# A change to a kernel

A Trainium2 kernel in raw Bass. Each change is traced through the code before it is run; then its result is given, and at the end why.

## The inputs

From the reference program:

~~~python
D_MODEL = 1024
BATCH = 1
SEQ = 256
DEPTH = 1
MIX_WIDTH = D_MODEL
HEAD_DIM = 64
ATTN_WIDTH = MIX_WIDTH // 2
N_ATTN_HEADS = ATTN_WIDTH // HEAD_DIM
CONV_WIDTH = MIX_WIDTH - ATTN_WIDTH
CONV_GROUPS = 8
CONV_KERNEL = 31
MOBA_BLOCK = 256
MOBA_TOPK = 3
Q_CHUNK = 32
N_BUCKETS = 32
MAX_DISTANCE = 1024
FFN_HIDDEN = 2816
FFN_CONV = 3
EPS = 1e-6
NEG = -1e30
kernel_name = "hymba_moba_conformer_convffn_adaln"
_drawn_inputs = setup_inputs
def setup_inputs(seed: int = 0) -> dict:
    key = jax.random.key(seed)
    ks = jax.random.split(key, 20)
    D, F = D_MODEL, FFN_HIDDEN
    n_in = 3 * ATTN_WIDTH + 2 * CONV_WIDTH
    nrm = jax.random.normal
    f32 = jnp.float32
    return {
        "x": nrm(ks[0], (BATCH, SEQ, D), f32),
        "c": nrm(ks[1], (BATCH, D), f32),
        "rel_bias": 0.5 * nrm(ks[2], (N_ATTN_HEADS, N_BUCKETS), f32),
        "ada_w": 0.5 * D ** -0.5 * nrm(ks[3], (DEPTH, D, 6 * D), f32),
        "ada_b": 0.02 * nrm(ks[4], (DEPTH, 6 * D), f32),
        "norm1_g": 1.0 + 0.05 * nrm(ks[5], (DEPTH, D), f32),
        "w_in": D ** -0.5 * nrm(ks[6], (DEPTH, D, n_in), f32),
        "q_norm_g": 1.0 + 0.05 * nrm(ks[7], (DEPTH, HEAD_DIM), f32),
        "k_norm_g": 1.0 + 0.05 * nrm(ks[8], (DEPTH, HEAD_DIM), f32),
        "conv_dw_w": CONV_KERNEL ** -0.5 * nrm(ks[9], (DEPTH, CONV_KERNEL, CONV_WIDTH), f32),
        "conv_dw_b": 0.02 * nrm(ks[10], (DEPTH, CONV_WIDTH), f32),
        "conv_norm_g": 1.0 + 0.05 * nrm(ks[11], (DEPTH, CONV_WIDTH), f32),
        "conv_norm_b": 0.02 * nrm(ks[12], (DEPTH, CONV_WIDTH), f32),
        "w_out": MIX_WIDTH ** -0.5 * nrm(ks[13], (DEPTH, MIX_WIDTH, D), f32),
        "norm2_g": 1.0 + 0.05 * nrm(ks[14], (DEPTH, D), f32),
        "w_up": D ** -0.5 * nrm(ks[15], (DEPTH, D, 2 * F), f32),
        "ffn_dw_w": FFN_CONV ** -0.5 * nrm(ks[16], (DEPTH, FFN_CONV, 2 * F), f32),
        "ffn_dw_b": 0.02 * nrm(ks[17], (DEPTH, 2 * F), f32),
        "w_down": F ** -0.5 * nrm(ks[18], (DEPTH, F, D), f32),
    }
def setup_inputs(seed=0):
    import zlib
    import numpy as np
    out = dict(_drawn_inputs(seed))
    spreads = {}
    factors = {'rel_bias': 2.933,
     'ada_b': 2.775,
     'norm1_g': 6.585,
     'q_norm_g': 8.0,
     'k_norm_g': 8.0,
     'conv_dw_b': 8.0,
     'conv_norm_g': 7.189,
     'conv_norm_b': 29.733,
     'norm2_g': 3.757,
     'ffn_dw_b': 8.0}
    for name, (base, spread) in spreads.items():
        noise = np.random.default_rng([zlib.crc32(name.encode()), seed]).standard_normal(out[name].shape)
        drawn = base * np.exp(spread * noise) if base else spread * noise
        out[name] = __import__('jax').numpy.asarray(drawn.astype(out[name].dtype))
    for name, factor in factors.items():
        out[name] = (out[name] * factor).astype(out[name].dtype)
    return out
~~~

## The kernel

This version passes the check below. Parts that the changes do not touch are left out, as marked.

~~~python
import math
from contextlib import ExitStack
import numpy as np
import concourse.bass as bass
from concourse import mybir
D_MODEL, SEQ = 1024, 256
HEADS, HEAD_DIM = 8, 64
CONV_TAPS, FFN_TAPS = 31, 3
FFN_HIDDEN = 2816
N_BUCKETS, MAX_DISTANCE = 32, 1024
EPS, NEG = 1e-6, -1e30
P = 128
KT = D_MODEL // P
ST = SEQ // P
CT = D_MODEL // 2 // P
FT = FFN_HIDDEN // P
SLOT = 2048
# ... lines 18 to 25 left out
SHARED_K = 3
FIRST = 2
STREAM = [("ada", 0), ("conv", 0), ("ada", 1), ("ada", 2), ("conv", 1),
# ... lines 29 to 39 left out
OUT_TILES = list(range(KT))
# ... lines 41 to 57 left out
SPLIT = [x for x in STREAM if x[0] != "ada"]
FROM = {x: n for n, x in enumerate(STREAM)}
AT = {x: n for n, x in enumerate(LOADS)}
SP_AT = {x: m for m, x in enumerate(SPLIT)}
POOL_LOW = range(SP_AT["conv", 3], SP_AT["out", 3])
DVE_LOW = [m for m in range(len(SPLIT)) if m not in POOL_LOW]
RAW, PARTS = 6, 3
# ... lines 65 to 67 left out
PIECE = SLOT // 4
COLS = {}
_at = 0
for _name, _n in [("c", KT), ("norm1_g", KT), ("norm2_g", KT), ("sh1_b", KT), ("sc1_b", KT), ("sh2_b", KT),
                  ("sc2_b", KT), ("conv_w", CT * CONV_TAPS), ("conv_b", CT), ("gn_g", CT), ("gn_b", CT),
                  ("ffn_w", 2 * FT * FFN_TAPS), ("ffn_b", 2 * FT), ("q_g", 1), ("k_g", 1)]:
    COLS[_name] = (_at, _n)
    _at += _n
# ... lines 76 to 83 stand in the diff
    nf = np.maximum(d, 1).astype(np.float32)
    large = exact + (np.log(nf / np.float32(exact)) / np.float32(math.log(MAX_DISTANCE / exact))
                     * np.float32(N_BUCKETS - exact)).astype(np.int32)
    b = np.where(d < exact, d, np.minimum(large, N_BUCKETS - 1))
    return [(int(v), int(d[b == v][0]), int(d[b == v][-1])) for v in np.unique(b)]
def hymba_layer(nc, stream, x_t, x_rows, cols_in, ada_b_gates, rel_bias, out):
# ... lines 90 to 94 left out
    with ctx:
        def sb(name, shape, dt=f32):
            return ctx.enter_context(nc.sbuf_tensor(name, shape, dt))
        def sem(name):
            return ctx.enter_context(nc.semaphore(name))
        bank = [ctx.enter_context(nc.psum_tensor(f"bank{i}", [P, 512], f32)) for i in range(8)]
        raw = sb("raw", [P, RAW, SLOT])
        w_hi = sb("w_hi", [P, PARTS, SLOT], f32r)
# ... lines 103 to 109 stand in the diff
        cols = sb("cols", [P, N_COLS])
        silu_c = sb("silu_c", [P, KT])
# ... lines 112 to 121 left out
        from_group = sb("from_group", [48, 8, P], f32r)
# ... lines 123 to 127 left out
        glu_gate = sb("glu_gate", [P, 2, SEQ])
        glu = sb("glu", [P, CT, SEQ + CONV_TAPS - 1])
        conv = sb("conv", [P, CT, SEQ])
# ... lines 131 to 133 left out
        gn_inv = sb("gn_inv", [P, ST, 64])
        qk = sb("qk", [P, CT, 2 * SEQ])
        qk_sq = gate[:, :, :].rearrange("p i (a b) -> p (i a) b", a=2)
        qk_rows = mod_rows
# ... lines 138 to 166 left out
        norm1_copied, norm1_turned, norm1_read, norm1_scale = (
            sem(s) for s in ("norm1_copied", "norm1_turned", "norm1_read", "norm1_scale"))
        qk_rs_hi, gn_rs_hi, groups_ready = sem("qk_rs_hi"), sem("gn_rs_hi"), sem("groups_ready")
        pool_step, ones_ready, consts_ready = sem("pool_step"), sem("ones_ready"), sem("consts_ready")
        ada_used, w_used = sem("ada_used"), sem("w_used")
        lo_pool, lo_shared = sem("lo_pool"), sem("lo_shared")
        hi_piece, lo_piece = sem("hi_piece"), sem("lo_piece")
        hi_done, lo_done = sem("hi_done"), sem("lo_done")
        silu_c_ready, xsq_left, xsq_right, ssq_ready, rms_ready = (
            sem(s) for s in ("silu_c_ready", "xsq_left", "xsq_right", "ssq_ready", "rms_ready"))
        mod_rows_ready, mod_cols_ready = sem("mod_rows_ready"), sem("mod_cols_ready")
        mod_cols_read = sem("mod_cols_read")
        gates_turned, g1_ready, gates_stored, gate2_ready = (
            sem(s) for s in ("gates_turned", "g1_ready", "gates_stored", "gate2_ready"))
        sh2_rows, g2_step, g2_summed, g2_rows = (sem(s) for s in ("sh2_rows", "g2_step", "g2_summed", "g2_rows"))
        xn_full, xn_hi, xn_lo, xn_lo_pool = (sem(s) for s in ("xn_full", "xn_hi", "xn_lo", "xn_lo_pool"))
        sig_ready, glu_ready = sem("sig_ready"), sem("glu_ready")
        first_tap, tap = sem("first_tap"), sem("tap")
        qk_raw, qk_sq_ready, qk_ssq, qk_rows_out, qk_rows_turned, qk_std, qk_inverted, qk_turned, qk_rs, qk_bc, qk_normed = (
            sem(s) for s in ("qk_raw", "qk_sq_ready", "qk_ssq", "qk_rows_out", "qk_rows_turned", "qk_std", "qk_inverted", "qk_turned", "qk_rs", "qk_bc", "qk_normed"))
        v_ready, rinv_ready, xhat_ready, mixed = sem("v_ready"), sem("rinv_ready"), sem("xhat_ready"), sem("mixed")
        scores, biased, exped, inverted, weighed, turned, turned_copied, attended, att_hi, att_lo = (
            sem(s) for s in ("scores", "biased", "exped", "inverted", "weighed", "turned", "turned_copied", "attended",
                             "att_hi", "att_lo"))
# ... lines 191 to 197 stand in the diff
        tap2, tap1, tap0, gated, hidden, hid_hi_ready, hid_lo_ready, down_done = (
            sem(s) for s in ("tap2", "tap1", "tap0", "gated", "hidden", "hid_hi_ready", "hid_lo_ready", "down_done"))
        out_part, out_ready, out_left, stored = sem("out_part"), sem("out_ready"), sem("out_left"), sem("stored")
        def col(name, i=0):
            a, _ = COLS[name]
            return cols[:, a + i:a + i + 1]
# ... lines 204 to 206 left out
        def slot(kind, i):
            return raw[:, AT[kind, i] % RAW, :]
        def arrived(eng, kind, i):
            eng.wait_ge(raw_ready[AT[kind, i] % RAW], ARRIVED[kind, i])
        def low_made(eng, m):
            if m in POOL_LOW:
                eng.wait_ge(lo_pool, POOL_LOW.index(m) + 1)
# ... lines 214 to 217 left out
        def conv_sum(j):
            return bank[CONV_BANK[j // 2]][:, (j % 2) * SEQ:(j % 2) * SEQ + SEQ]
# ... lines 220 to 222 left out
        OUT_AT = ((4, 0), (4, 1), (3, 0), (3, 1), (2, 0), (2, 1), (7, 0), (6, 0))
# ... lines 224 to 226 left out
        def out_sum(n):
            b, half = OUT_AT[n]
            return bank[b][:, half * SEQ:half * SEQ + SEQ]
# ... lines 230 to 273 left out
        def _(pool):
# ... lines 275 to 312 left out
            for k in range(POOL_LOWS):
# ... lines 314 to 317 left out
                nc.gpsimd.tensor_tensor(act_lo[:, k, :], xmod[:, k, :], act_hi[:, k, :].bitcast(f32),
                                        ALU.subtract).then_inc(xn_lo_pool, 1)
# ... lines 320 to 322 left out
            def split_lo(m, pieces):
                pool.wait_ge(hi_done, m + 1)
                arrived(pool, *SPLIT[m])
                pool.wait_ge(w_used, m - PARTS + 1)
                split_lo_pieces(m, 0, SLOT, SLOT // pieces).then_inc(lo_pool, 1)
            def split_lo_pieces(m, begin, end, n):
                for a in range(begin, end, n):
                    last = nc.gpsimd.tensor_tensor(w_lo[:, m % PARTS, a:a + n], slot(*SPLIT[m])[:, a:a + n],
                                                   w_hi[:, m % PARTS, a:a + n].bitcast(f32), ALU.subtract)
                return last
            def gn_square(g):
# ... lines 334 to 351 stand in the diff
            pool.wait_ge(weighed, 4)
            split_lo_pieces(out2, 0, SLOT // 2, SLOT // 8)
            pool.wait_ge(hi_done, out2 + 1)
            pool.wait_ge(weighed, 6)
            split_lo_pieces(out2, SLOT // 2, SLOT, SLOT // 8).then_inc(lo_pool, 1)
            for n in range(1, 5):
# ... lines 358 to 360 left out
                nc.gpsimd.tensor_tensor(xmod[:, 0, :], xmod[:, 0, :], xmod[:, n, :], ALU.add).then_inc(x2_sum, 1)
# ... lines 362 to 364 left out
            pool.wait_ge(qk_ssq, 1)
# ... lines 366 to 373 left out
        def _(act):
            def split_hi(m):
                if m >= len(SPLIT):
                    return
                arrived(act, *SPLIT[m])
                if m >= PARTS:
                    act.wait_ge(w_used, m - PARTS + 1)
                nc.scalar.activation(w_hi[:, m % PARTS, :], slot(*SPLIT[m]), ACT.Copy).then_inc(hi_done, 1)
            def split_hi_half(m, half):
                cut = slice(half * D_MODEL, (half + 1) * D_MODEL)
                arrived(act, *SPLIT[m])
                act.wait_ge(w_used, m - PARTS + 1)
                last = nc.scalar.activation(w_hi[:, m % PARTS, cut], slot(*SPLIT[m])[:, cut], ACT.Copy)
                if half == 1:
                    last.then_inc(hi_done, 1)
                elif m == out2:
                    last.then_inc(hi_half, 1)
# ... lines 391 to 394 left out
            act.wait_ge(cols_ready, 16)
            nc.scalar.activation(silu_c[:, :], cols_of("c"), ACT.Silu).then_inc(silu_c_ready, 1)
# ... lines 397 to 402 stand in the diff
                act.wait_ge(ada_used, k + 1)
                if k >= 2:
                    act.wait_ge(norm1_turned, k - 1)
                nc.scalar.activation(mod_rows[:, (k % 2) * 2 * P:(k % 2 + 1) * 2 * P], bank[2 + k % 2][:, 0:2 * P],
                                     ACT.Copy).then_inc(norm1_copied, 1)
            act.wait_ge(ssq_ready, 1)
            nc.scalar.activation(rms[:, :], bank[7][:, 0:SEQ], ACT.Sqrt, scale=1.0 / D_MODEL,
                                 bias=eps[:, :]).then_inc(rms_ready, 1)
            def xn_high(k):
                act.wait_ge(xhat_ready, k + 1)
                act.wait_ge(norm1_scale, k + 1)
                nc.scalar.activation(act_hi[:, k, :], xt[:, k, :], ACT.Identity, scale=scale[:, 0, k:k + 1],
                                     bias=shift[:, 0, k:k + 1]).then_inc(xn_hi, 1)
            def split_hi_first(m):
# ... lines 417 to 422 stand in the diff
                if k == 3:
# ... lines 424 to 439 stand in the diff
            def qk_raw_out(j):
                act.wait_ge(w_used, SP_AT["qk", j] + 1)
                nc.scalar.activation(qk[:, j, :], bank[j % 2][:, :], ACT.Copy).then_inc(qk_raw, 1)
                nc.scalar.activation(qk_sq[:, j, :], bank[j % 2][:, :], ACT.Square).then_inc(qk_sq_ready, 1)
            def after(m):
                kind, i = SPLIT[m]
                if kind == "conv":
                    conv_gate(i)
                elif kind == "qk":
# ... lines 449 to 468 stand in the diff
                    act.wait_ge(biased, n + 1)
                    nc.scalar.activation(prob[:, h % 2, a:b], prob[:, h % 2, a:b], ACT.Exp, scale=-1.0, bias=npeak[:, n:n + 1],
                                         accum_out=total[:, n:n + 1]).then_inc(exped, 1)
            def turn_copy(h):
                act.wait_ge(turned, h + 1)
                if h >= 2:
                    act.wait_ge(attended, h // 2)
                nc.scalar.activation(prob_t[:, h % 2, :], bank[h % 2][:, 0:384], ACT.Copy).then_inc(turned_copied, 1)
            def att_hi_part(j):
                act.wait_ge(attended, j + 1)
                nc.scalar.activation(act_hi[:, j, :], bank[5][:, 0:SEQ], ACT.Copy).then_inc(att_hi, 1)
            def gn_rows():
                act.wait_ge(gn_ssq, 1)
                nc.scalar.activation(qk_rows[:, 0:SEQ], bank[6][:, 0:SEQ], ACT.Copy).then_inc(gn_rows_out, 1)
# ... lines 483 to 487 left out
            def sh2_rows_out():
                act.wait_ge(ada_used, 2 * KT)
                act.wait_ge(glu_ready, CT)
                nc.scalar.activation(gate_rows1[64:, :], bank[2][64:, :], ACT.Copy).then_inc(sh2_rows, 1)
            def mod_rows_out():
                act.wait_ge(ada_used, 2 * KT + KT // 2)
                nc.scalar.activation(mod_rows[:, :], bank[7][:, :], ACT.Copy).then_inc(mod_rows_ready, 1)
            def gn_swish(j):
                act.wait_ge(gn_scaled, j + 1)
                nc.scalar.activation(xmod[:, CT + j, :], conv[:, j, :], ACT.Silu, bias=col("gn_b", j)).then_inc(gn_silu, 1)
            def v_out():
                act.wait_ge(w_used, SP_AT["v", 1] + 1)
# ... lines 500 to 510 stand in the diff
            exps(0)
            exps(1)
            turn_copy(0)
            turn_copy(1)
# ... lines 515 to 544 stand in the diff
            for n in range(KT):
                act.wait_ge(x2_cols, n + 1)
                nc.scalar.activation(xmod[:, n, :], xt[:, n, :], ACT.Square).then_inc(x2_sq, 1)
            act.wait_ge(x2_ssq, 1)
            nc.scalar.activation(rms2[:, :], bank[5][:, 0:2 * ST:2], ACT.Sqrt, scale=1.0 / D_MODEL,
                                 bias=eps[:, :]).then_inc(x2_std, 1)
            act.wait_ge(x2_rs, 1)
            nc.scalar.activation(diag[:, 1, :], ident[:, :], ACT.Copy, scale=rinv2[:, 1:2]).then_inc(x2_diag_act, 1)
            for k in range(KT):
                act.wait_ge(x2_scaled, k + 1)
                nc.scalar.activation(act_hi[:, k, :], xmod[:, k, :], ACT.Identity, bias=shift[:, 1, k:k + 1]).then_inc(xn2_hi, 1)
            split_hi(SP_AT["up", 2])
            act.wait_ge(x2_turned, 1)
            for i in range(2 * ST):
                nc.scalar.activation(xr[:, i // 2, (i % 2) * 512:(i % 2) * 512 + 512], bank[i][:, :], ACT.Copy).then_inc(x2_rows, 1)
# ... lines 560 to 588 left out
        def _(dve):
            def split_lo(m):
                if m >= len(SPLIT):
                    return
                dve.wait_ge(hi_done, m + 1)
                arrived(dve, *SPLIT[m])
                if m >= PARTS:
                    dve.wait_ge(w_used, m - PARTS + 1)
                nc.vector.tensor_tensor(w_lo[:, m % PARTS, :], slot(*SPLIT[m]), w_hi[:, m % PARTS, :].bitcast(f32),
                                        ALU.subtract).then_inc(lo_done, 1)
# ... lines 599 to 629 left out
            def gate1_shift2_columns():
                dve.wait_ge(gates_turned, 1)
                turned_rows = bank[2][:, :].rearrange("p (j q r) -> p q j r", j=4, q=4)
                nc.vector.tensor_copy(g1[:, :].rearrange("p (q j) -> p q j", q=2), turned_rows[:, 0:2, :, 0]).then_inc(g1_ready, 1)
                nc.vector.tensor_tensor(shift[:, 1, :].rearrange("p (q j) -> p q j", q=2), turned_rows[:, 2:4, :, 0],
                                        cols_of("sh2_b").rearrange("p (q j) -> p q j", q=2), ALU.add).then_inc(mod_cols_read, 1)
            def scale2_columns():
# ... lines 637 to 651 left out
            def g2_products(i):
                arrived(dve, "gate2", i)
                for h in range(2):
# ... lines 655 to 659 left out
                    else:
                        dve.wait_ge(g2_step, k)
                        nc.vector.scalar_tensor_tensor(g2_part, some, silu_c[:, k:k + 1], g2_part, ALU.mult,
                                                       ALU.add).then_inc(g2_step, 1)
            def g2_rows_out():
                dve.wait_ge(g2_summed, 1)
                nc.vector.tensor_tensor(gates_b[64:, :], bank[UP_BANK[0][0]][64:, :], gates_b[64:, :], ALU.add).then_inc(g2_rows, 1)
            for k in range(KT):
                nc.vector.tensor_tensor(xt[:, k, :], xt[:, k, :], rinv[:, :], ALU.mult).then_inc(xhat_ready, 1)
                norm1_columns(k)
                dve.wait_ge(xhat_ready, k + 1)
                nc.vector.tensor_scalar(xmod[:, k, :], xt[:, k, :], scale[:, 0, k:k + 1], shift[:, 0, k:k + 1],
                                        ALU.mult, ALU.add).then_inc(xn_full, 1)
                if k >= POOL_LOWS:
                    xn_low(k)
                if k == 0:
                    split_lo_first(0)
# ... lines 677 to 683 stand in the diff
                    j, i = TAPS[n_tap]
# ... lines 685 to 692 stand in the diff
                    to = conv_sum(j)[:, back:] if back else conv[:, j, :]
                    nc.vector.scalar_tensor_tensor(to, glu[:, j, CONV_TAPS - 1:CONV_TAPS - 1 + SEQ - back], w,
                                                   conv_sum(j)[:, back:], ALU.mult, ALU.add).then_inc(tap, 1)
                    done_taps[0] = n_tap + 1
            def after(m):
# ... lines 698 to 706 stand in the diff
                both = conv[:, 2 * g:2 * g + 2, :].rearrange("p a b -> p (a b)")
                nc.vector.tensor_tensor(both, both, bank[GN_BANK[g]][:, :], ALU.subtract).then_inc(gn_centred, 1)
            dve.wait_ge(consts_ready, 1)
# ... lines 710 to 715 stand in the diff
                    taps(TAPS_AT[m - 2])
            def gn_scale(j):
                dve.wait_ge(gn_sq, CT)
                dve.wait_ge(gn_bc, j // 2 + 1)
                half = slice((j % 2) * SEQ, (j % 2) * SEQ + SEQ)
                nc.vector.scalar_tensor_tensor(conv[:, j, :], conv[:, j, :], col("gn_g", j),
                                               bank[GN_BANK[j // 2]][:, half], ALU.mult, ALU.mult).then_inc(gn_scaled, 1)
            def mix_high(j):
                dve.wait_ge(gn_silu, j + 1)
                nc.vector.tensor_copy(act_hi[:, CT + j, :], xmod[:, CT + j, :]).then_inc(mix_hi, 1)
            def mix_low(j):
                dve.wait_ge(mix_hi, j + 1)
                nc.vector.tensor_tensor(act_lo[:, CT + j, :], xmod[:, CT + j, :], act_hi[:, CT + j, :].bitcast(f32),
                                        ALU.subtract).then_inc(mix_lo, 1)
            def qk_normalise(j):
                dve.wait_ge(qk_bc, j + 1)
                dve.wait_ge(qk_raw, j + 1)
                for part, gain in enumerate((q_gain[:, :], col("k_g"))):
                    cut = slice(part * SEQ, (part + 1) * SEQ)
                    nc.vector.scalar_tensor_tensor(qk[:, j, cut], qk[:, j, cut], gain, bank[j % 2][:, cut], ALU.mult,
                                                   ALU.mult).then_inc(qk_normed, 1)
# ... lines 737 to 758 left out
            def att_lo_part(j):
                dve.wait_ge(att_hi, j + 1)
                nc.vector.tensor_tensor(act_lo[:, j, :], bank[5][:, 0:SEQ], act_hi[:, j, :].bitcast(f32),
                                        ALU.subtract).then_inc(att_lo, 1)
            def gn_inverse():
                dve.wait_ge(gn_std, 1)
                twice = gn_inv[:, :, :].rearrange("p t (b c) -> p t b c", b=2)[:, :, :, 0:8]
                nc.vector.reciprocal(twice, gn_stat[:, :].rearrange("p (t c) -> p t c", t=ST).unsqueeze(2).to_broadcast([P, ST, 2, 8])
                                     ).then_inc(gn_inverted, 1)
            def gn_parts():
# ... lines 769 to 771 left out
                nc.vector.tensor_tensor(rstd[32:40, :], bank[6][32:40, 0:SEQ], rstd[32:40, :].bitcast(f32),
                                        ALU.subtract).then_inc(gn_rs, 1)
            def invert_qk():
# ... lines 775 to 811 stand in the diff
            weigh(7)
# ... lines 813 to 823 stand in the diff
            split_lo(SP_AT["out", 3])
            split_lo(SP_AT["up", 0])
            dve.wait_ge(x_again, 16)
            dve.wait_ge(g1_ready, 1)
            def x2_column(n):
                dve.wait_ge(mixed, n // 2 + 1 if n < 6 else n - 2)
                nc.vector.scalar_tensor_tensor(xt[:, n, :], out_sum(n), g1[:, n:n + 1], xt[:, n, :], ALU.mult,
                                               ALU.add).then_inc(x2_cols, 1)
            for n in range(KT):
                x2_column(n)
            m, cut = SP_AT["up", 1], slice(0, SHARED_K * 2 * P)
            dve.wait_ge(hi_done, m + 1)
            arrived(dve, "up", 1)
            dve.wait_ge(w_used, m - PARTS + 1)
            nc.vector.tensor_tensor(w_lo[:, m % PARTS, cut], slot("up", 1)[:, cut], w_hi[:, m % PARTS, cut].bitcast(f32),
                                    ALU.subtract).then_inc(lo_shared, 1)
# ... lines 840 to 857 left out
            cut = slice(SHARED_K * 2 * P, SLOT)
# ... lines 859 to 898 left out
            for i in range(2 * ST - 1):
                half = slice((i % 2) * 512, (i % 2) * 512 + 512)
# ... lines 901 to 915 left out
        def _(pe):
            def product(o, stat, mov, first, last):
                (sh, sl), (mh, ml) = stat, mov
                nc.tensor.matmul(o, sh, mh, start=first, stop=False)
                nc.tensor.matmul(o, sh, ml, start=False, stop=False)
                return nc.tensor.matmul(o, sl, mh, start=False, stop=last)
            def weights(m, a, n):
                hi, lo = parts(m)
                return hi[:, a:a + n], lo[:, a:a + n]
            def acts(k, a, n):
                return act_hi[:, k, a:a + n], act_lo[:, k, a:a + n]
            def ready(m):
                low_made(pe, m)
                pe.wait_ge(hi_done, m + 1)
# ... lines 930 to 941 left out
            def late_ada(n):
                for _ in range(n):
                    late_row(*late_rows.pop(0))
# ... lines 945 to 980 left out
            def first_products(k, tiles=range(FIRST)):
# ... lines 982 to 1003 left out
            first_products(0, (0,))
# ... lines 1005 to 1007 left out
            first_products(1, (0,))
            first_products(2, (0,))
            ada_rows(3)
            first_products(0, (1,))
            ada_columns(3)
            first_products(1, (1,))
            ada_rows(4)
            first_products(2, (1,))
# ... lines 1016 to 1023 stand in the diff
                for c in range(2):
                    for k in range(KT):
# ... lines 1026 to 1036 stand in the diff
                for j in range(CT):
                    pe.wait_ge(qk_sq_ready, j + 1)
                    last = nc.tensor.matmul(bank[6][32 * j:32 * j + 32, :], to_group[:, :], qk_sq[:, j, :],
                                            start=True, stop=True)
                last.then_inc(qk_ssq, 1)
            def qk_rows_turn():
                pe.wait_ge(qk_rows_out, 1)
                for t in range(ST):
                    for part in range(2):
                        a = part * SEQ + t * P
                        last = nc.tensor.transpose(bank[6][:, (2 * t + part) * P:(2 * t + part + 1) * P],
                                                   qk_rows[:, a:a + P], ident[:, :])
# ... lines 1049 to 1055 left out
            def gn_means(g):
                pe.wait_ge(tap, PAIR_TAPS[g])
                for c in range(2):
                    last = nc.tensor.matmul(bank[GN_BANK[g]][:, c * SEQ:(c + 1) * SEQ], half_mean[:, :],
                                            conv[:, 2 * g + c, :], start=True, stop=True)
                last.then_inc(gn_mean, 1)
# ... lines 1062 to 1069 stand in the diff
                late_ada(ADA_AFTER.get(("qk", j), 0))
                if j == 2:
                    gn_means(0)
            def qk_spread(j):
# ... lines 1074 to 1077 left out
                else:
                    pe.wait_ge(qk_sq_ready, CT)
# ... lines 1080 to 1096 left out
            def gn_turn():
                pe.wait_ge(gn_inverted, 1)
                for t in range(ST):
                    last = nc.tensor.transpose(bank[6][0:40, t * P:(t + 1) * P], gn_inv[:, t, 0:40], ident[:, :])
                last.then_inc(gn_turned, 1)
            def gn_spread(g):
                pe.wait_ge(gn_rs, 1)
                for c in (2 * g, 2 * g + 1):
                    o = bank[GN_BANK[g]][:, (c % 2) * SEQ:(c % 2) * SEQ + SEQ]
                    last = nc.tensor.matmul(o, from_group[0:40, c, :], rstd[0:40, :], start=True, stop=True)
                last.then_inc(gn_bc, 1)
            def v_half(i, t, ks=range(KT // 2)):
                m = SP_AT["v", i]
                ready(m)
                for k in ks:
                    kk = i * KT // 2 + k
                    last = product(bank[4 + t][:, :], acts(kk, t * P, P), weights(m, k * 512, 512),
                                   kk == 0, kk == KT - 1)
                return last
            def pair_scores(p):
                pe.wait_ge(qk_normed, 2 * CT if p == 0 else 2 * (p + 1))
                if p >= 1:
                    pe.wait_ge(turned_copied, 2 * p)
                for t, (a, b, _) in enumerate(ROWS):
                    for e in range(2):
                        r = slice(64 * e, 64 * e + 64)
                        last = nc.tensor.matmul(bank[e][:, a:b], qk[r, p, t * P:(t + 1) * P], qk[r, p, SEQ:SEQ + b - a],
                                                start=True, stop=True)
                last.then_inc(scores, 1)
# ... lines 1126 to 1130 left out
            def pair_values(p):
# ... lines 1132 to 1134 left out
                for block, a, b, c in ((0, 0, SEQ, 0), (1, SEQ, 384, P)):
                    for e in range(2):
                        of_head = slice((2 * p + e) * 64, (2 * p + e + 1) * 64)
# ... lines 1138 to 1140 left out
            def turn_gates():
                pe.wait_ge(mod_rows_ready, 1)
                pe.wait_ge(sh2_rows, 1)
# ... lines 1144 to 1154 stand in the diff
                if k >= CT:
                    pe.wait_ge(mix_lo, k - CT + 1)
                else:
# ... lines 1158 to 1222 stand in the diff
            out_part(5, range(KT)).then_inc(w_used, 1)
            ready(SP_AT["out", 3])
            pe.wait_ge(mix_lo, CT)
# ... lines 1226 to 1369 left out
        "conv_b": by_tile(a["conv_dw_b"][0]), "gn_g": by_tile(a["conv_norm_g"][0]), "gn_b": by_tile(a["conv_norm_b"][0]),
# ... lines 1371 to 1397 left out
~~~

## The check

Each version is built for the chip and then run in the instruction-level simulator with its race detector on. The run must end, and the outputs must be finite and agree with the reference within bounds. A version can fail by a data race, a semaphore race, a deadlock, NaN or inf, wrong values, a read of memory that it has not written, or a refusal by the build. The simulator fills memory that was never written with NaN and refuses most reads of bytes that still belong to an earlier tile.

## Change 1, to the kernel above

~~~diff
--- before.py
+++ after.py
@@ -76,8 +76,9 @@
 N_COLS = _at
 TAPS = [(t, i) for p in (0, 2) for i in range(1, CONV_TAPS) for t in (p, p + 1)]
 PAIR_TAPS = (len(TAPS) // 2, len(TAPS))
-TAPS_AT = (16, 17, 15, 15, 14, 27)
+TAPS_AT = (15, 17, 18, 18, 17, 35)
 CONV_BANK = (7, 3)
+PAIR_BANK = ((0, 4), (1, 5), (3, 6), (1, 5))
 def bucket_ranges():
     d = np.arange(SEQ)
     exact = N_BUCKETS // 2
@@ -103,7 +104,7 @@
         w_lo = sb("w_lo", [P, PARTS, SLOT], f32r)
         xt = sb("xt", [P, KT, SEQ])
         xmod = sb("xmod", [P, KT, SEQ])
-        act_hi = sb("act_hi", [P, KT, SEQ], f32r)
+        act_hi = sb("act_hi", [P, KT + 1, SEQ], f32r)
         act_lo = sb("act_lo", [P, KT, SEQ], f32r)
         xr = sb("xr", [P, ST, D_MODEL])
         gate = sb("gate", [P, 2, D_MODEL])
@@ -191,7 +192,7 @@
         gn_mean, gn_centred, gn_sq, gn_ssq, gn_rows_out, gn_rows_turned, gn_std, gn_inverted, gn_turned, gn_rs, gn_bc, gn_scaled, gn_silu, mix_hi, mix_lo = (
             sem(s) for s in ("gn_mean", "gn_centred", "gn_sq", "gn_ssq", "gn_rows_out", "gn_rows_turned", "gn_std", "gn_inverted", "gn_turned", "gn_rs", "gn_bc", "gn_scaled",
                              "gn_silu", "mix_hi", "mix_lo"))
-        hi_half = sem("hi_half")
+        hi_half, conv_half, tap_zero = sem("hi_half"), sem("conv_half"), sem("tap_zero")
         x2_cols, x2_sq, x2_sum, x2_ssq, x2_std, x2_rs, x2_diag, x2_diag_act, x2_bc, x2_scaled, xn2_hi, xn2_lo, x2_turned, x2_rows = (
             sem(s) for s in ("x2_cols", "x2_sq", "x2_sum", "x2_ssq", "x2_std", "x2_rs", "x2_diag", "x2_diag_act", "x2_bc", "x2_scaled",
                              "xn2_hi", "xn2_lo", "x2_turned", "x2_rows"))
@@ -334,18 +335,24 @@
                 pool.wait_ge(gn_centred, g + 1)
                 for c in (2 * g, 2 * g + 1):
                     nc.gpsimd.tensor_tensor(xmod[:, c, :], conv[:, c, :], conv[:, c, :], ALU.mult).then_inc(gn_sq, 1)
-            for m in range(POOL_LOW[0], SP_AT["v", 1]):
+            m = POOL_LOW[0]
+            pool.wait_ge(hi_done, m + 1)
+            arrived(pool, *SPLIT[m])
+            pool.wait_ge(w_used, m - PARTS + 1)
+            pool.wait_ge(conv_half, 1)
+            split_lo_pieces(m, 0, SLOT // 2, SLOT // 4).then_inc(conv_half, 1)
+            split_lo_pieces(m, SLOT // 2, SLOT, SLOT // 4).then_inc(lo_pool, 1)
+            for m in range(POOL_LOW[1], SP_AT["v", 1]):
                 split_lo(m, 4)
             gn_square(0)
             split_lo(SP_AT["v", 1], 4)
             split_lo(SP_AT["out", 0], 4)
+            gn_square(1)
             out1, out2 = SP_AT["out", 1], SP_AT["out", 2]
             pool.wait_ge(hi_done, out1 + 1)
             arrived(pool, *SPLIT[out1])
             pool.wait_ge(w_used, out1 - PARTS + 1)
-            split_lo_pieces(out1, 0, SLOT // 2, SLOT // 8)
-            gn_square(1)
-            split_lo_pieces(out1, SLOT // 2, SLOT, SLOT // 8).then_inc(lo_pool, 1)
+            split_lo_pieces(out1, 0, SLOT, SLOT // 8).then_inc(lo_pool, 1)
             pool.wait_ge(hi_half, 1)
             arrived(pool, *SPLIT[out2])
             pool.wait_ge(w_used, out2 - PARTS + 1)
@@ -397,6 +404,7 @@
             nc.scalar.activation(spare[:, 1:2], eps[:, :], ACT.Sqrt)
             act.wait_ge(consts_ready, 1)
             nc.scalar.activation(from_group[:, :, :], groups, ACT.Copy).then_inc(groups_ready, 1)
+            nc.scalar.activation(act_hi[:, KT, :], gn_inv[:, 0, 0:1].to_broadcast([P, SEQ]), ACT.Copy)
             act.wait_ge(table_ready, 16)
             nc.scalar.activation(table_neg[:, :], table[:, :], ACT.Copy, scale=-1.0).then_inc(table_negated, 1)
             def copy_rows(k):
@@ -417,6 +425,12 @@
                 arrived(act, *SPLIT[m])
                 nc.scalar.activation(w_hi[:, m, 0:PIECE], slot(*SPLIT[m])[:, 0:PIECE], ACT.Copy).then_inc(hi_piece, 1)
                 nc.scalar.activation(w_hi[:, m, PIECE:], slot(*SPLIT[m])[:, PIECE:], ACT.Copy).then_inc(hi_done, 1)
+            def first_pair_hi(half):
+                cut = slice(half * D_MODEL, (half + 1) * D_MODEL)
+                arrived(act, *SPLIT[FIRST])
+                last = nc.scalar.activation(w_hi[:, FIRST, cut], slot(*SPLIT[FIRST])[:, cut], ACT.Copy)
+                if half == 1:
+                    last.then_inc(hi_done, 1)
             copy_rows(0)
             split_hi_first(0)
             for k in range(KT):
@@ -424,16 +438,17 @@
                     split_hi_first(1)
                 if k >= 1:
                     copy_rows(k)
-                if k == KT - 1:
-                    split_hi(FIRST)
+                if k >= KT - 2:
+                    first_pair_hi(k - KT + 2)
                 xn_high(k)
             def conv_gate(j):
                 act.wait_ge(w_used, SP_AT["conv", j] + 1)
                 if j >= 2:
                     act.wait_ge(glu_ready, j - 1)
-                nc.scalar.activation(glu_gate[:, j % 2, :], bank[j % 2][:, 0:SEQ], ACT.Sigmoid).then_inc(sig_ready, 1)
-            def first_taps(p):
-                for j in (p, p + 1):
+                nc.scalar.activation(glu_gate[:, j % 2, :], bank[PAIR_BANK[j][0]][:, 0:SEQ],
+                                     ACT.Sigmoid).then_inc(sig_ready, 1)
+            def first_taps():
+                for j in (2, 3):
                     act.wait_ge(glu_ready, j + 1)
                     nc.scalar.activation(conv_sum(j), glu[:, j, 0:SEQ], ACT.Identity, scale=col("conv_w", j * CONV_TAPS),
                                          bias=col("conv_b", j)).then_inc(first_tap, 1)
@@ -449,20 +464,21 @@
                     qk_raw_out(i)
                     if i == CT - 1:
                         nc.scalar.activation(spare[:, 0:1], eps[:, :], ACT.Sqrt)
-                        act.wait_ge(qk_ssq, 1)
-                        nc.scalar.activation(qk_rows[:, :], bank[6][:, :], ACT.Copy).then_inc(qk_rows_out, 1)
             def qk_deviation():
                 act.wait_ge(qk_rows_turned, 1)
                 by_head = bank[6][:, :].rearrange("p (i j r) -> p i j r", i=2 * ST, j=CT)[:, :, :, 0:2]
                 nc.scalar.activation(qk_stat[:, :].rearrange("p (i j r) -> p i j r", i=2 * ST, j=CT), by_head,
                                      ACT.Sqrt, scale=1.0 / HEAD_DIM, bias=eps[:, :]).then_inc(qk_std, 1)
-            for m in range(SP_AT["v", 1] + 1):
-                if m >= 1:
+            after(0)
+            for m in range(1, SP_AT["v", 1] + 1):
+                if m == 1:
+                    after(1)
+                elif m >= 3:
                     after(m - 1)
-                if 1 <= m <= SP_AT["v", 1] - 2:
+                if m <= SP_AT["v", 1] - 2:
                     split_hi(m + 2)
-                if m in (2, 4):
-                    first_taps(m - 2)
+                if m == CT:
+                    first_taps()
             def exps(h):
                 for t, (a, b, _) in enumerate(ROWS):
                     n = 2 * h + t
@@ -500,11 +516,13 @@
                 for t in range(ST):
                     nc.scalar.activation(v[:, t, :], bank[4 + t][:, :], ACT.Copy).then_inc(v_ready, 1)
             out1, out2, out3 = (SP_AT["out", j] for j in (1, 2, 3))
+            split_hi(SP_AT["out", 0])
+            act.wait_ge(qk_ssq, 1)
+            nc.scalar.activation(qk_rows[:, :], bank[6][:, :], ACT.Copy).then_inc(qk_rows_out, 1)
             qk_deviation()
-            sh2_rows_out()
-            split_hi(SP_AT["out", 0])
             split_hi_half(out1, 0)
             split_hi_half(out1, 1)
+            sh2_rows_out()
             gn_rows()
             gn_deviation()
             nc.scalar.activation(half2[:, 0:1], eps[:, :], ACT.Exp)
@@ -515,30 +533,30 @@
             v_out()
             exps(2)
             exps(3)
+            att_hi_part(0)
+            turn_copy(2)
+            turn_copy(3)
             split_hi_half(out2, 0)
-            turn_copy(2)
-            att_hi_part(0)
-            turn_copy(3)
             mod_rows_out()
+            exps(4)
+            att_hi_part(1)
+            exps(5)
             split_hi_half(out2, 1)
-            exps(4)
-            exps(5)
-            att_hi_part(1)
             turn_copy(4)
             turn_copy(5)
             exps(6)
+            exps(7)
             att_hi_part(2)
-            exps(7)
             nc.scalar.activation(spare[:, 0:1], eps[:, :], ACT.Silu)
             turn_copy(6)
+            turn_copy(7)
             gn_swish(0)
-            turn_copy(7)
+            gn_swish(1)
+            gn_swish(2)
             split_hi_half(out3, 0)
-            gn_swish(1)
             att_hi_part(3)
-            gn_swish(2)
+            split_hi_half(out3, 1)
             gn_swish(3)
-            split_hi_half(out3, 1)
             split_hi(SP_AT["up", 0])
             nc.scalar.activation(half2[:, 0:1], eps[:, :], ACT.Sqrt)
             split_hi(SP_AT["up", 1])
@@ -677,7 +695,11 @@
                 elif k == 2:
                     split_lo_first(1)
                 elif k == KT - 1:
-                    split_lo(FIRST)
+                    dve.wait_ge(hi_done, FIRST + 1)
+                    arrived(dve, *SPLIT[FIRST])
+                    for cut, made in ((slice(0, D_MODEL), conv_half), (slice(D_MODEL, SLOT), lo_done)):
+                        nc.vector.tensor_tensor(w_lo[:, FIRST, cut], slot(*SPLIT[FIRST])[:, cut],
+                                                w_hi[:, FIRST, cut].bitcast(f32), ALU.subtract).then_inc(made, 1)
             done_taps, glus = [0], [0]
             def taps(n):
                 for n_tap in range(done_taps[0], min(done_taps[0] + n, len(TAPS))):
@@ -685,8 +707,10 @@
                     if glus[0] <= j:
                         return
                     w = col("conv_w", j * CONV_TAPS + i)
-                    if i == 1:
-                        dve.wait_ge(first_tap, j // 2 * 2 + 2)
+                    if i == 1 and j < 2:
+                        dve.wait_ge(tap_zero, 2)
+                    elif i == 1:
+                        dve.wait_ge(first_tap, 2)
                     else:
                         dve.wait_ge(tap, TAPS.index((j, i - 1)) + 1)
                     back = CONV_TAPS - 1 - i
@@ -698,9 +722,14 @@
                 kind, j = SPLIT[m]
                 if kind == "conv":
                     dve.wait_ge(sig_ready, j + 1)
-                    nc.vector.tensor_tensor(glu[:, j, CONV_TAPS - 1:], bank[4 + j if j < FIRST else j % 2][:, SEQ:2 * SEQ],
+                    nc.vector.tensor_tensor(glu[:, j, CONV_TAPS - 1:], bank[PAIR_BANK[j][1]][:, SEQ:2 * SEQ],
                                             glu_gate[:, j % 2, :], ALU.mult).then_inc(glu_ready, 1)
                     glus[0] += 1
+            def tap_zeros():
+                for j in (0, 1):
+                    dve.wait_ge(glu_ready, j + 1)
+                    nc.vector.tensor_scalar(conv_sum(j), glu[:, j, 0:SEQ], col("conv_w", j * CONV_TAPS), col("conv_b", j),
+                                            ALU.mult, ALU.add).then_inc(tap_zero, 1)
             def gn_centre(g):
                 dve.wait_ge(gn_mean, g + 1)
                 dve.wait_ge(tap, PAIR_TAPS[g])
@@ -710,6 +739,8 @@
             for m in range(SP_AT["v", 0] + 1):
                 if m >= 1:
                     after(m - 1)
+                if m == 2:
+                    tap_zeros()
                 if m == SP_AT["v", 0] - 1:
                     gn_centre(0)
                 if 2 <= m < SP_AT["v", 0]:
@@ -775,37 +806,37 @@
                 twice = qk_inv[:, :, :].rearrange("p t (b c) -> p t b c", b=4)[:, :, 0:3:2, :]
                 nc.vector.reciprocal(twice, qk_stat[:, :].rearrange("p (t c) -> p t c", t=ST).unsqueeze(2).to_broadcast([P, ST, 2, 16])
                                      ).then_inc(qk_inverted, 1)
-            taps(len(TAPS) - 16 - done_taps[0])
+            taps(len(TAPS))
             dve.wait_ge(qk_std, 1)
             invert_qk()
-            taps(len(TAPS))
             qk_parts()
             g1_rows()
+            qk_normalise(0)
             gn_centre(1)
-            for j in range(CT):
+            for j in range(1, CT):
                 qk_normalise(j)
             dve.wait_ge(bias_ready, 16)
-            gn_inverse()
             add_bias(0)
             add_bias(1)
+            gn_inverse()
+            gate1_shift2_columns()
             weigh(0)
             weigh(1)
             gn_parts()
-            gn_scale(0)
-            gn_scale(1)
             add_bias(2)
             add_bias(3)
             weigh(2)
             weigh(3)
-            gate1_shift2_columns()
-            gn_scale(2)
+            gn_scale(0)
             att_lo_part(0)
-            gn_scale(3)
+            gn_scale(1)
             add_bias(4)
             add_bias(5)
+            att_lo_part(1)
             weigh(4)
             weigh(5)
-            att_lo_part(1)
+            gn_scale(2)
+            gn_scale(3)
             add_bias(6)
             add_bias(7)
             weigh(6)
@@ -813,11 +844,11 @@
             att_lo_part(2)
             mix_high(0)
             mix_low(0)
+            scale2_columns()
+            att_lo_part(3)
             mix_high(1)
-            att_lo_part(3)
             mix_low(1)
             mix_high(2)
-            scale2_columns()
             mix_low(2)
             mix_high(3)
             mix_low(3)
@@ -1016,8 +1047,9 @@
             ada_columns(4)
             for k in range(5, KT):
                 ada_rows(k)
-                first_products(k - 2)
+                first_products(k - 2, (0,))
                 ada_columns(k)
+                first_products(k - 2, (1,))
             first_products(KT - 2)
             first_products(KT - 1)
             def pair(m, to):
@@ -1026,11 +1058,23 @@
                         last = product(bank[to][:, c * SEQ:(c + 1) * SEQ], weights(m, k * 2 * P + c * P, P),
                                        acts(k, 0, SEQ), k == 0, k == KT - 1)
                 last.then_inc(w_used, 1)
+            def conv_pair(j):
+                m = SP_AT["conv", j]
+                pe.wait_ge(hi_done, m + 1)
+                pe.wait_ge(conv_half, j - FIRST + 1)
+                if j == FIRST:
+                    pe.wait_ge(norm1_copied, KT)
+                else:
+                    pe.wait_ge(glu_ready, FIRST)
+                for k in range(KT):
+                    if k == KT // 2:
+                        ready(m)
+                    for c in range(2):
+                        last = product(bank[PAIR_BANK[j][c]][:, c * SEQ:(c + 1) * SEQ], weights(m, k * 2 * P + c * P, P),
+                                       acts(k, 0, SEQ), k == 0, k == KT - 1)
+                last.then_inc(w_used, 1)
             for j in range(FIRST, CT):
-                m = SP_AT["conv", j]
-                ready(m)
-                pe.wait_ge(glu_ready, j - 1)
-                pair(m, j % 2)
+                conv_pair(j)
                 late_ada(ADA_AFTER.get(("conv", j), 0))
             def qk_squares():
                 pe.wait_ge(gn_centred, 1)
@@ -1062,8 +1106,10 @@
             for j in range(CT):
                 m = SP_AT["qk", j]
                 ready(m)
-                if j < 2:
-                    pe.wait_ge(glu_ready, CT - 1 + j)
+                if j == 0:
+                    pe.wait_ge(glu_ready, 1)
+                elif j == 1:
+                    pe.wait_ge(glu_ready, CT)
                 else:
                     pe.wait_ge(qk_sq_ready, j - 1)
                 pair(m, j % 2)
@@ -1144,11 +1190,6 @@
                 for j in range(4):
                     last = nc.tensor.transpose(bank[2][:, j * P:(j + 1) * P], gate_rows1[:, j * P:(j + 1) * P], ident[:, :])
                 last.then_inc(gates_turned, 1)
-            def clear_sums(banks):
-                m = SP_AT["out", 0]
-                pe.wait_ge(hi_done, m + 1)
-                for b in banks:
-                    nc.tensor.matmul(bank[b][:, :], from_group[0:8, 7, :], w_hi[0:8, m % PARTS, 0:512], start=True, stop=False)
             def out_part(i, tiles):
                 m, k = SP_AT["out", i // 2], OUT_TILES[i]
                 ready(m)
@@ -1158,65 +1199,71 @@
                     pe.wait_ge(att_lo, k + 1)
                 if i == 0 and tiles[-1] >= 6:
                     pe.wait_ge(mod_rows_ready, 2)
+                    pe.wait_ge(g1_ready, 1)
+                    pe.wait_ge(mod_cols_read, 1)
+                    pe.wait_ge(gn_scaled, 2)
+                elif i == 0:
+                    pe.wait_ge(gn_scaled, CT)
                 for n in tiles:
                     last = out_product(i, n)
                 return last
             def out_product(i, n):
-                return product(out_sum(n), weights(SP_AT["out", i // 2], (i % 2) * D_MODEL + n * P, P),
-                               acts(OUT_TILES[i], 0, SEQ), i == 0 and n >= 6, i == KT - 1 and n % 2 == 1 or i == KT - 1 and n == 6)
+                wh, wl = weights(SP_AT["out", i // 2], (i % 2) * D_MODEL + n * P, P)
+                xh, xl = acts(OUT_TILES[i], 0, SEQ)
+                if i == 0 and n < 6 and n % 2 == 0:
+                    nc.tensor.matmul(bank[OUT_AT[n][0]][:, :], wh, act_hi[:, 0::KT, :], start=True, stop=False)
+                else:
+                    nc.tensor.matmul(out_sum(n), wh, xh, start=(i == 0 and n >= 6), stop=False)
+                nc.tensor.matmul(out_sum(n), wh, xl, start=False, stop=False)
+                return nc.tensor.matmul(out_sum(n), wl, xh, start=False,
+                                        stop=i == KT - 1 and (n % 2 == 1 or n == 6))
             tiles_a, tiles_b = range(4), range(4, KT)
             qk_squares()
-            late_ada(1)
+            v_half(0, 0)
             qk_rows_turn()
-            v_half(0, 0)
+            v_half(0, 1).then_inc(w_used, 1)
             qk_turn()
-            v_half(0, 1).then_inc(w_used, 1)
-            v_half(1, 0)
             gn_means(1)
-            turn_gates()
             qk_spread(0)
             qk_spread(1)
-            late_ada(1)
+            v_half(1, 0)
             qk_spread(2)
             gn_squares()
             qk_spread(3)
             gn_rows_turn()
+            turn_gates()
             pair_scores(0)
             v_half(1, 1).then_inc(w_used, 1)
+            gn_turn()
             head_turn(0)
-            gn_turn()
             head_turn(1)
+            late_ada(1)
+            pair_scores(1)
             gn_spread(0)
-            pair_scores(1)
-            late_ada(2)
             pe.wait_ge(v_ready, ST)
             pair_values(0)
+            late_ada(2)
             head_turn(2)
-            gn_spread(1)
             head_turn(3)
             late_ada(1)
             pair_scores(2)
             pair_values(1)
-            pe.wait_ge(g1_ready, 1)
-            pe.wait_ge(mod_cols_read, 1)
-            clear_sums((4, 2))
+            gn_spread(1)
             out_part(0, tiles_b)
+            out_part(1, tiles_b)
             head_turn(4)
-            pe.wait_ge(gn_scaled, CT)
-            clear_sums((3,))
             head_turn(5)
+            pair_scores(3)
             out_part(0, tiles_a)
-            pair_scores(3)
             pair_values(2)
-            out_part(1, tiles_a)
-            out_part(1, tiles_b).then_inc(w_used, 1)
+            out_part(1, tiles_a).then_inc(w_used, 1)
             head_turn(6)
             head_turn(7)
-            out_part(2, tiles_b)
-            pair_values(3)
             out_part(2, tiles_a)
             pe.wait_ge(turned_copied, HEADS)
             turn_mod_rows(0)
+            pair_values(3)
+            out_part(2, tiles_b)
             out_part(3, tiles_a)
             out_part(3, tiles_b).then_inc(w_used, 1)
             out_part(4, range(KT))
~~~

### Trace

**Step 1. The hunks in order.**
1. `TAPS_AT` is re-paced. `PAIR_BANK` gives each conv pair two PSUM banks.
2. `act_hi` grows to KT+1 = 9 tiles (1 KiB per partition). Semaphores `conv_half` and `tap_zero` are added.
3. Pool: the first `POOL_LOW` slot is split in halves through `conv_half`; `gn_square(1)` moves ahead of `out1`.
4. ACT: a write of `act_hi[:, KT, :]` from `gn_inv`; `first_pair_hi`; `conv_gate` reads `PAIR_BANK`; `first_taps` serves only j = 2, 3; `qk_rows`, `sh2_rows_out` and the attention calls move.
5. DVE: the low part of `FIRST` in halves, `tap_zeros` in bank 7, `glu` from `PAIR_BANK`, a new tail order.
6. PE: `conv_pair`, new bank waits for qk, `clear_sums` gone, zero seeding through `act_hi[:, 0::KT, :]`, and a reordered tail in which `late_ada` calls move.

**Step 2. Do the conv banks clash?** Conv 2 goes to banks 3 and 6, conv 3 to banks 1 and 5. Bank 3 held norm1 rows, and `pe.wait_ge(norm1_copied, KT)` covers their eight copies. Conv 3 reuses conv 1's banks behind `glu_ready` 2; that product reads bank 5 and needs `sig_ready` 2, so ACT's read of bank 1 has also ended. The qk pair 0 needs bank 0 and waits `glu_ready` 1; pair 1 needs bank 1 and waits `glu_ready` 4. Bank 3 later takes `conv_sum(2)`: ACT writes it after its own sigmoid, behind `glu_ready`. Earlier users of bank 6 are in lines left out.

**Step 3. Can the half-slot hand-over be met out of order?** DVE increments `conv_half` after columns 0:1024 of slot 2, then `lo_done` after the rest. Pool waits `conv_half` 1 before issuing its own increment, so value 1 has only DVE's source and value 2 only Pool's. PE waits 1 for j = 2 and 2 for j = 3. At k = 4 the weight offset is 4·256 = 1024, exactly the second half, and `ready(m)` stands there. Closed.

**Step 4. Is the first tap on DVE ordered?** `tap_zeros` runs at m == 2, after `after(0)` and `after(1)`. It writes bank 7 from `glu[:, j, 0:SEQ]`, waiting `glu_ready`. One earlier bank 7 reader is ACT's square root, and the normalised input depends on its result, so conv 0 and its gate come later. `dve.wait_ge(tap_zero, 2)` precedes tap 1. The operands are two fp32 column scalars, an SBUF input and a 4-byte PSUM output, which the Trainium skill's page "PSUM — Partial Sum Buffer" allows VectorE to write.

**Step 5. Does the zero seed reach the right columns?** `0::KT` over nine tiles selects tiles 0 and 8. `OUT_TILES[0]` is 0, so the 512-column product puts w·x0 in the first half and w·0 in the second, setting the bits of both. For n = 0, 2, 4 these are banks 4, 3, 2; odd n then accumulates. This needs `gn_inv[:, 0, 0:1]` to be zero at ACT's read after `consts_ready`; its initial writer is in left-out lines. The write carries no increment, but later ACT completions on its strict FIFO precede any output product. DVE's later overwrite of `gn_inv` follows `gn_std` from ACT.

**Step 6. Are the moved late ada rows all still issued?** `late_ada(n)` runs `late_row(*late_rows.pop(0))` n times. The explicit calls before the change are: 1 after `qk_squares()`, 1 after `qk_spread(1)`, 2 after `pair_scores(1)`, and 1 after `head_turn(3)`, which makes 5. After the change they are: 1 after `head_turn(1)`, 2 after `pair_values(0)`, and 1 after `head_turn(3)`, which makes 4. One row has gone. The calls driven by `ADA_AFTER` for conv and qk stay, and `ADA_AFTER` itself is in no hunk. Could its total S already cover the loss?

**Step 7. Counting the rows.** The ada weight has 6144 columns over KT = 8 row tiles; at 2048 columns a slot that is 24 slots. The second gate has its own `"gate2"` slots for 1024 columns, four of them. That leaves 20, matching ACT's `ada_used` wait of `2 * KT + KT // 2` = 20. Eight are norm1 rows (`copy_rows` waits up to 8), so 12 are late: eight behind `act.wait_ge(ada_used, 2 * KT)` and four more for `mod_rows_out`. The body of `late_row` is left out; one slot and one `ada_used` increment per row is the reading that these waits support.

Before the change 5 + S pops must supply 12, so S ≥ 7; more than 12 would pop an empty list, so S = 7. The call placement agrees: 7 plus the call after `qk_squares()` gives the 8 needed at `turn_gates`, and 1 + 2 + 1 gives the last 4.

**Step 8. Where the new version stands.** After the qk loop `ada_used` is 8 + 7 = 15. On ACT, after the two halves of `out1`, comes `sh2_rows_out()` with `act.wait_ge(ada_used, 2 * KT)`, that is 16. ACT stops there. `gn_rows()`, the producer of `gn_rows_out`, is queued behind it.

On PE, the tail is `qk_squares`, `v_half(0, 0)`, `qk_rows_turn`, the spreads, `gn_squares`, `gn_rows_turn`, `turn_gates`, `pair_scores(0)`, the head turns, and only then the first `late_ada(1)`. `turn_gates` waits `pe.wait_ge(sh2_rows, 1)`, and `sh2_rows` is incremented only inside the blocked `sh2_rows_out`. The first `late_ada(1)`, which would bring `ada_used` to 16, stands behind `turn_gates` in PE's program order. ACT waits for PE and PE waits for ACT.

**Step 9. Could another call supply the sixteenth row?** `first_products` is now called twice per k with one tile each, which splits the same work. `conv_pair` contains no row, and its loop keeps the same `late_ada(ADA_AFTER.get(("conv", j), 0))`. `clear_sums` held none. Even if ACT passed 16, the total would be 8 + 7 + 4 = 19 and `mod_rows_out` would wait for 20, holding PE at `mod_rows_ready` 2. The shortage blocks in either place.

**Step 10. Remaining places.** `out_part(0, tiles_b)` waits `gn_scaled` 2 for bank 6 and `g1_ready` and `mod_cols_read` for bank 2; `tiles_a` waits `gn_scaled` 4 for bank 3. These waits replace those of the removed `clear_sums` block. Bank 4 is covered by `mod_rows_ready` 2, since `mod_rows_out` follows `v_out` on ACT.

**Step 11. Weighing.** The zero source in `gn_inv` and the early life of bank 6 rest on unseen lines and show no fault. The missing late row blocks on every schedule, before any output is stored. The forecast is a deadlock between ACT at `sh2_rows_out` and PE in the tail; the remaining doubt is the unprinted `ADA_AFTER`, inferred to total 7.

Verdict before the run: it deadlocks (chance of passing: 13 in 100).

### Result

The version deadlocked.

~~~text
DeadlockException: Deadlock detected!
simulate(): machine quiescent with 11 timeline(s) still parked — deadlock:
  Core 0: PE waits for DVE, DVE waits for PE.
  Core 0: PE is stuck at I-2755 (Matmult, kernel.py:1128): qk_normed (Sem168) is 0 and must be >= 2. DVE I-1362 (TensorScalarPtr, kernel.py:766) would add 1, but comes 3 instructions after I-1358, where DVE is stuck; 7 more instructions would add to it.
  Core 0: DVE is stuck at I-1358 (EventSemaphore, just before kernel.py:669): ada_used (Sem126) is 15 and must be >= 16. PE I-2814 (Matmult, kernel.py:968) would add 1, but comes 45 instructions after I-2755, where PE is stuck; 3 more instructions would add to it.
  Core 0: PL is stuck at I-379 (TensorTensor, kernel.py:337): gn_centred (Sem184) is 1 and must be >= 2. DVE I-1366 (TensorTensor, kernel.py:737) would add 1, but comes 6 instructions after I-1358, where DVE is stuck.
  Core 0: ACT is stuck at I-560 (EventSemaphore, just before kernel.py:507): ada_used (Sem126) is 15 and must be >= 16. PE I-2814 (Matmult, kernel.py:968) would add 1, but comes 45 instructions after I-2755, where PE is stuck; 3 more instructions would add to it.
  Core 0: SP is stuck at I-126 (DMACopy, kernel.py:2
~~~

## Trying a fix

Steps 6 and 8 found the missing row: ada_used is 15 where ACT and DVE need 16. PE stops before turn_gates, at qk_normed 2, likely inside qk_spread(2), with 45 instructions before the next row. The lost late_ada(1) must return ahead of that, after qk_squares(), its proven place.

~~~diff
--- before.py
+++ after.py
@@ -1220,4 +1220,5 @@
             tiles_a, tiles_b = range(4), range(4, KT)
             qk_squares()
+            late_ada(1)
             v_half(0, 0)
             qk_rows_turn()
~~~

The row brings ada_used to 16 before qk_spread(2), so DVE can reach qk_normalise(0) and ACT can pass sh2_rows_out. The explicit calls again total five, and the later four bring the count to 20 for mod_rows_out. The remaining risk is a second fault in the reordered tail or in the zero seed, whose source gn_inv is first written in left-out lines. The count argument outweighs that risk. Chance of passing: 86 in 100.

The patched version passed the check.

The run confirms that one row ahead of `qk_rows_turn()` is enough for the check; the patched version was not run on a chip. The patch cures the fault. It gives up only the removal of that row from the head of the tail. Any printed place after the qk loop and before `qk_spread(2)` would likely also serve. The try guessed at the unprinted body of `qk_spread`. No run tested the other hunks alone, so none is proven singly.

## Why change 1 failed

The deciding rule is the code's: each engine runs in program order, so a wait can end only if the increments it counts do not stand behind a wait that depends on it. Here the row PE owed DVE stood behind PE's own wait for DVE. Before the change the deleted call supplied that row ahead of every spread. A chip would hang too; the debugging-hangs page of the Trainium skill lists unsatisfiable semaphore waits as a cause.

The trace in hindsight. Steps 6 to 8 decided it with the count of rows. Step 7 inferred S from unprinted `ADA_AFTER` and `late_row`; the message's count and its remaining increments support both.

Step 8 is false in "ACT waits for PE and PE waits for ACT": PE never reaches `turn_gates`. The reported cycle is PE with DVE, whose wait lies in left-out lines. Step 11 repeats this in "a deadlock between ACT at `sh2_rows_out` and PE in the tail": ACT is stuck as well, but outside the reported cycle.

Step 9's second shortage was not run; the patched version does not have it. Steps 2 and 5 rested partly on left-out lines, and so did step 10 where it ties `gn_scaled` to banks, since `GN_BANK` is not printed.

To carry over. When a reordering moves or removes calls that each issue the next item of a list, add up the items before and after. Then check, for every wait on their count and on every engine, that the calls it needs do not stand behind something that depends on that wait.
